# A change to a kernel

A Trainium2 kernel in raw Bass. Each change is traced through the code before it is run; then its result is given, and at the end why.

## The inputs

From the reference program:

~~~python
D_MODEL = 1024
BATCH = 1
SEQ = 512
DEPTH = 1
CHUNK = 64
Q_BLOCK = 128
ROPE_THETA = 10000.0
EPS = 1e-6
GN_EPS = 1e-5
NEG_BIG = -1e30
A_HEADS = 8
A_HEAD_DIM = 64
IDX_HEADS = 8
IDX_DIM = 64
TOPK_MAX = 256
A_WIDTH = A_HEADS * A_HEAD_DIM
R_HEADS = 4
R_QK_DIM = 128
R_V_DIM = 256
R_WIDTH = R_HEADS * R_V_DIM
D_FF = 2816
PLE_DIM = 256
IN_SPLITS = (
    A_HEADS * A_HEAD_DIM,
    A_HEAD_DIM,
    A_HEAD_DIM,
    IDX_HEADS * IDX_DIM,
    IDX_DIM,
    IDX_HEADS,
    R_HEADS * R_QK_DIM,
    R_HEADS * R_QK_DIM,
    R_HEADS * R_V_DIM,
    R_HEADS * R_V_DIM,
    D_MODEL,
    D_MODEL,
)
IN_WIDTH = sum(IN_SPLITS)
N_MIXERS = 4
NORM_EPS = 1e-6
GLA_HEADS = 4
GLA_DK = D_MODEL // 2
GLA_DV = D_MODEL
GLA_RANK = 16
GLA_TAU = 16.0
GLA_CHUNK = 64
GLA_IN = 2 * GLA_DK + 2 * GLA_DV + GLA_RANK
RWKV_HEAD = 64
RWKV_HEADS = D_MODEL // RWKV_HEAD
RWKV_DECAY_RANK = 64
RWKV_A_RANK = 64
RWKV_GATE_RANK = 128
RWKV_GN_EPS = 64e-5
RWKV_SHIFT_MIXES = 6
SB_HEADS = 16
def setup_inputs(seed=0):
    out = dict(first_inputs(seed))
    for name, value in second_inputs(seed + 1).items():
        if name != "x":
            out[name + "_2"] = value
    return out
def setup_inputs(seed=0):
    import zlib
    import numpy as np
    out = dict(_drawn_inputs(seed))
    spreads = {}
    factors = {'ffn1_norm': 3.48,
     'ret_gn': 4.979,
     'ffn2_norm': 3.613,
     'ple_norm': 31.231,
     'l0_gla_out_norm_2': 5.097,
     'l0_norm2_2': 4.155,
     'l0_ffn_conv_b_2': 4.284,
     'final_norm_2': 8.376}
    for name, (base, spread) in spreads.items():
        noise = np.random.default_rng([zlib.crc32(name.encode()), seed]).standard_normal(out[name].shape)
        drawn = base * np.exp(spread * noise) if base else spread * noise
        out[name] = jnp.asarray(drawn.astype(out[name].dtype))
    for name, factor in factors.items():
        out[name] = (out[name] * factor).astype(out[name].dtype)
    return out
~~~

## The kernel

This version passes the check below. Parts that the changes do not touch are left out, as marked.

~~~python
from contextlib import ExitStack
import numpy as np
import concourse.bass as bass
from concourse import mybir
F32 = mybir.dt.float32
F32R = mybir.dt.float32r
I32 = mybir.dt.int32
ALU = mybir.AluOpType
ACT = mybir.ActivationFunctionType
AX_X = mybir.AxisListType.X
P = 128
S = 512
NT = S // P
D = 1024
KD = D // P
FF = 2816
KF = FF // P
CHUNK = 64
TOPK = min(256, S // 4)
TOPK_STEPS = 8
A_HEADS, A_DIM = 8, 64
AVW = A_DIM + A_HEADS
R_HEADS, R_QK, R_V = 4, 128, 256
G_HEADS, G_DK, G_DV, G_RANK, G_TAU = 4, 128, 256, 16, 16.0
PLE = 256
NORM_EPS, GN_EPS = 1e-6, 1e-5
NEG_BIG = -1e30
SCORE_MAX = 3.0e38
TAKEN = -3.0e38
RING = 4
BANKS = 4
SLAB = 8 * P
DOWN_SLABS = 3
DOWN_LAST = (KF - 2 * 8) * P
TWO_PI = 2.0 * np.pi
PI_A = 6.28125
PI_B = float(np.float32(np.floor((TWO_PI - PI_A) * 2 ** 21) / 2 ** 21))
PI_C = float(np.float32(TWO_PI - PI_A - PI_B))
PI_MAX = 3.1415925
VECTORS = [("ffn1_norm", KD), ("mix_norm", KD), ("ret_gn", KD), ("ffn2_norm", KD), ("ple_norm", KD),
           ("final_norm", KD), ("l0_norm1", KD), ("gla_out_norm", KD), ("l0_norm2", KD), ("final_norm_2", KD),
           ("b_alpha", 4), ("conv_w0", 2 * KF), ("conv_w1", 2 * KF), ("conv_w2", 2 * KF), ("conv_b", 2 * KF)]
COL = {name: sum(n for _, n in VECTORS[:i]) for i, (name, _) in enumerate(VECTORS)}
NCOLS = sum(n for _, n in VECTORS)
C_ID, C_MASK, C_INV_A, C_INV_R, C_SGN_A, C_SGN_R, NCONST = 0, P, P + CHUNK, P + CHUNK + 1, P + CHUNK + 2, P + CHUNK + 3, P + CHUNK + 4
MIX = [("rg", 0, 0),
# ... lines 47 to 90 left out
PLE_STEPS = [("pgate", 0), ("pgate", 1), ("pproj", 0), ("pproj", 1)] + [("pgate", m) for m in range(2, KD)]
GLA = [("alow",), ("gv", 0), ("alpha",), ("gk", 0), ("cum",), ("gq", 0), ("gpre", 0), ("gv", 1), ("gsc", 0),
# ... lines 93 to 99 left out
PROJECTS = {"avw": (1, 1), "rv": (2, 2), "rg": (1, 1), "kk": (1, 1), "iq": (1, 1), "rq": (1, 1), "rk": (1, 1),
# ... lines 101 to 103 left out
GATES = ("rg", "ga", "gb", "pgate", "gr")
ROPE = ("kk", "iq", "aq", "rq", "rk")
class Plan:
    def __init__(self):
        self.slabs = self.tiles = self.mids = 0
        self.release = []
        self.width = []
        self.first = {}
    def up(self, name):
        self.first[name] = (self.slabs, self.tiles)
        for _ in range(2 * KF):
            self.tiles += 1
            self.release.append(("tile", self.tiles))
            self.width.append(SLAB)
        self.slabs += 2 * KF
    def down(self, name):
        self.first[name] = (self.slabs, self.tiles)
        for _ in range(KD):
            self.tiles += 1
            for s in range(DOWN_SLABS - 1):
                self.mids += 1
                self.release.append(("mid", self.mids))
                self.width.append(SLAB)
            self.release.append(("tile", self.tiles))
            self.width.append(DOWN_LAST)
        self.slabs += KD * DOWN_SLABS
    def steps(self, name, steps):
        self.first[name] = (self.slabs, self.tiles)
        for step in steps:
            slabs, tiles = PROJECTS.get(step[0], (0, 0))
            self.first[step] = (self.slabs, self.tiles)
            self.tiles += tiles
            for _ in range(slabs):
                self.release.append(("tile", self.tiles))
                self.width.append({"avw": KD * AVW, "alow": KD * G_RANK}.get(step[0], SLAB))
            self.slabs += slabs
def layer_program(nc, A, out):
    plan = Plan()
# ... lines 142 to 150 left out
    N = plan.slabs
    with ExitStack() as ctx:
        def sb(name, shape, dt=F32, on=ctx):
            return on.enter_context(nc.sbuf_tensor(name, shape, dt))
        def sem(name):
            return ctx.enter_context(nc.semaphore(name))
# ... lines 157 to 162 left out
        tmp = sb("tmp", [P, 6, S])
        side = sb("side", [P, 2, S])
        ssum = sb("ssum", [P, S])
        rstd = sb("rstd", [P, S])
        ones = sb("ones", [P, P])
        cols = sb("cols", [P, NCOLS])
        consts = sb("consts", [P, NCONST])
        eps = sb("eps", [P, 2])
        rstd_tok = sb("rstd_tok", [P, NT])
        small = sb("small", [P, 176])
        gate_t, up_t, sq = tmp[:, 0:2, :], tmp[:, 2:4, :], tmp[:, 4:6, :]
        gres, ssum2 = side[:, 0, :], side[:, 1, :]
        pt = sq
        cos_a, sin_a = side[:, 0, :], side[:, 1, :]
        neg_max, row_sum, row_max, row_inv = (small[:, c:c + 16] for c in (16, 32, 64, 80))
        v_mean = small[:, 56:64]
        top8 = small[:, 168:176]
        head_sq, head_root, head_x, head_rstd = (small[:, c:c + 16] for c in (96, 112, 128, 144))
        ident = consts[:, C_ID:C_ID + P]
        with ExitStack() as region:
            hid_hi = sb("hid_hi", [P, KF, S], F32R, region)
            hid_lo = sb("hid_lo", [P, KF, S], F32R, region)
        with ExitStack() as region:
            yr_hi = sb("yr_hi", [P, KD, S], F32R, region)
            yr_lo = sb("yr_lo", [P, KD, S], F32R, region)
# ... lines 188 to 191 left out
                bias = sb("bias", [P, NT * (NT + 1) // 2 * P], F32, inner)
# ... lines 193 to 230 left out
        acc = ctx.enter_context(nc.psum_tensor("acc", [P, BANKS, S], F32))
        aux = ctx.enter_context(nc.psum_tensor("aux", [P, 4, S], F32))
# ... lines 233 to 245 left out
        tile_freed = sem("tile_freed")
        u_hi_ready = sem("u_hi_ready")
        u_ready = sem("u_ready")
        sq_ready = sem("sq_ready")
        sq_added = sem("sq_added")
        stat_done = sem("stat_done")
        ms2_ready = sem("ms2_ready")
        root_ready = sem("root_ready")
        rstd_ready = sem("rstd_ready")
        dve_step = sem("dve_step")
# ... lines 256 to 284 left out
        ry_done = sem("ry_done")
        ry_sq = sem("ry_sq")
        ry_sum = sem("ry_sum")
        var_ready = sem("var_ready")
        ry_freed = sem("ry_freed")
        yr_ready = sem("yr_ready")
        split_in = sem("split_in")
        split_hi = sem("split_hi")
        split_ready = sem("split_ready")
        p_split = sem("p_split")
        h_updated = sem("h_updated")
        out_ready = sem("out_ready")
        al_ln = sem("al_ln")
        al_ready = sem("al_ready")
        gd_ready = sem("gd_ready")
        ge_ready = sem("ge_ready")
        gqk_ready = sem("gqk_ready")
        gke_done = sem("gke_done")
        gke_ready = sem("gke_ready")
        gs_done = sem("gs_done")
        gsc_ready = sem("gsc_ready")
        gkv_done = sem("gkv_done")
        gst_ready = sem("gst_ready")
        go_sq = sem("go_sq")
        gon_ready = sem("gon_ready")
        gt_done = sem("gt_done")
        branch_b = [gated_b[:, :], side[:, 0, :], side[:, 1, :], ssum[:, :]]
        SQ = [0, 8, 16, 24, 32, 48, 56, 64]
# ... lines 313 to 329 left out
        FFNS = 3
        def nth(steps, step):
            return steps.index(step)
        def gates_before(step):
            before = {"rg": 1, "ga": 1, "gb": 1, "pgate": 2, "gr": 2}[step[0]]
            return before * KF + nth(gate_steps, step)
# ... lines 336 to 339 left out
        TABLES = [(C_INV_A, 0.25, cos_a, None), (C_INV_A, 0.0, sin_a, C_SGN_A),
                  (C_INV_R, 0.25, up_t[:, 0, :], None), (C_INV_R, 0.0, up_t[:, 1, :], C_SGN_R)]
        GATES_FFN = [0, KF + nth(gate_steps, ("pgate", 0)), 2 * KF + len(gate_steps)]
# ... lines 343 to 345 left out
        def probs_of(b, hd):
            n = (b + 1) * P
            return probs[:, probs_at[b] + hd * n:probs_at[b] + (hd + 1) * n]
        def state_bank(c):
            at = (c // 2) % 2 * G_DV
            return aux[:, c // 4 * 2 + c % 2, at:at + G_DV]
        def blk(b):
            return slice(b * P, (b + 1) * P)
        def load_count(n):
            return 16 * (n // RING + 1)
        block = ctx.enter_context(nc.Block())
        @block.sync
        def _(sp):
            def load(n, src):
                if n >= RING:
                    sp.wait_ge(lo_ready, n - RING + 1)
                sp.dma_start(w_raw[:, n % RING, 0:plan.width[n]], src).then_inc(raw_loaded[n % RING], 16)
            def load_up(name, w, first=0):
                n0 = plan.first[name][0]
                with sp.Fori(first // RING, 2 * KF // RING) as i:
                    for j in range(RING):
                        sp.wait_ge(lo_ready, i * RING + (n0 + j - RING + 1))
                        sp.dma_start(w_raw[:, (n0 + j) % RING, :], w[i * RING + j]).then_inc(raw_loaded[(n0 + j) % RING], 16)
            def load_down(name, w):
                n0 = plan.first[name][0]
                with sp.Fori(0, 2) as i:
                    for j in range(4 * DOWN_SLABS):
                        width, at = plan.width[n0 + j], (j % DOWN_SLABS) * SLAB
                        sp.wait_ge(lo_ready, i * (4 * DOWN_SLABS) + (n0 + j - RING + 1))
                        sp.dma_start(w_raw[:, (n0 + j) % RING, 0:width],
                                     w[i * 4 + j // DOWN_SLABS][:, at:at + width]).then_inc(raw_loaded[(n0 + j) % RING], 16)
# ... lines 377 to 390 left out
            def load_mix(upto):
                while loaded[0] < min(upto, mix_end):
                    n = loaded[0]
                    load(n, A["w_avw"] if n == avw else A["w_mix"][n - mix0 - (n > avw)])
                    loaded[0] += 1
# ... lines 396 to 398 left out
            for step in MIX:
                n, t = plan.first[step]
                load_mix(n + 6)
                if step[0] in ROPE:
                    z = nth(rope_steps, step)
                    half = 64 if step[0] in ("rq", "rk") else 32
                    sp.wait_ge(tile_freed, t + 1)
                    for g in range(P // half):
                        to, of = g * half, (g ^ 1) * half
                        sp.dma_start(up_t[to:to + half, z % 2, :], gate_t[of:of + half, z % 2, :]).then_inc(swapped[z % 2], 16)
                if step == ("rot", "kk"):
                    sp.wait_ge(rope_ready, 1)
                    for rows in (slice(0, 64), slice(64, 128)):
                        sp.dma_start(ikd[rows, :], wts[0:64, 0:S]).then_inc(keys_copied, 16)
                        sp.dma_start(akd[rows, :], wts[64:128, 0:S]).then_inc(keys_copied, 16)
                if step[0] == "ry" and step[1] + 1 < R_HEADS:
                    sp.wait_ge(rw_ready, NT * (step[1] + 1))
                    sp.dma_start(dec[:, :], A["decay"][step[1] + 1]).then_inc(dec_loaded, 16)
            load_up("up2", A["w_up2"])
            load_down("down2", A["w_down2"])
            ple0 = plan.first["ple"][0]
            for n in range(ple0, ple0 + 4):
                load(n, A["w_ple"][n - ple0])
            sp.wait_ge(tile_done, plan.first["ple"][1])
            sp.dma_start(p_raw[:, :, :], A["pT"]).then_inc(ple_loaded, 16)
            for n in range(ple0 + 4, plan.first["gla"][0]):
                load(n, A["w_ple"][n - ple0])
            gla0 = plan.first["gla"][0]
            load(gla0, A["w_alow"])
            for n in range(gla0 + 1, gla0 + RING):
                load(n, A["w_gla"][n - gla0 - 1])
            sp.wait_ge(h_updated, KD)
            sp.dma_start(walpha[0:G_RANK, :], A["w_alpha"]).then_inc(ple_loaded, 16)
            for n in range(gla0 + RING, plan.first["up3"][0]):
                load(n, A["w_gla"][n - gla0 - 1])
            load_up("up3", A["w_up3"])
            load_down("down3", A["w_down3"])
            for c in range(KD):
                sp.wait_ge(out_ready, c + 1)
                sp.dma_start(out[c], h[:, c, :]).then_inc(out_stored, 16)
            sp.wait_ge(out_stored, 16 * KD)
        @block.gpsimd
        def _(pool):
            pool.memset(ones[:, :], 1.0).then_inc(consts_set, 1)
            pool.memset(eps[:, 0:1], NORM_EPS).then_inc(consts_set, 1)
            pool.memset(eps[:, 1:2], GN_EPS).then_inc(consts_set, 1)
            def lo_part(slot, width, count):
                pool.wait_ge(hi_ready, count)
                pool.tensor_tensor(w_lo[:, slot, 0:width], w_raw[:, slot, 0:width], w_hi[:, slot, 0:width].bitcast(F32),
                                   ALU.subtract).then_inc(lo_ready, 1)
            def lo_run(n0, n1):
                rounds = (n1 - n0) // RING
                if rounds:
                    with pool.Fori(0, rounds) as i:
                        for j in range(RING):
                            lo_part((n0 + j) % RING, SLAB, i * RING + (n0 + j + 1))
                for n in range(n0 + rounds * RING, n1):
                    lo_part(n % RING, SLAB, n + 1)
            def lo_down(n0):
                with pool.Fori(0, 2) as i:
                    for j in range(4 * DOWN_SLABS):
                        lo_part((n0 + j) % RING, plan.width[n0 + j], i * (4 * DOWN_SLABS) + (n0 + j + 1))
            def rotate(of):
# ... lines 462 to 465 left out
                x, y = gate_t[:, z % 2, :], up_t[:, z % 2, :]
                pool.wait_ge(tile_freed, plan.first[of][1] + 1)
                if kind in ("rq", "rk") and of[1]:
                    pool.wait_ge(rs_done, NT * of[1])
# ... lines 470 to 472 left out
                pool.wait_ge(swapped[z % 2], 16 * sum(2 if s[0] in ("rq", "rk") else 4 for s in rope_steps[z % 2:z + 1:2]))
                pool.tensor_tensor(y, y, sin, ALU.mult).then_inc(rotated, 1)
                pool.wait_ge(rotated, z + 1)
                pool.tensor_tensor(dst, dst, y, ALU.add).then_inc(rope_ready, 1)
            def at(name):
                return plan.first[name][0]
# ... lines 479 to 481 left out
            for step in MIX:
# ... lines 483 to 486 left out
                if step[0] == "rv":
                    for i in range(2):
                        pool.wait_ge(mean_ready, 2 * step[1] + i + 1)
                        part, mean = rv[:, step[1] % 2, 2 * i:2 * i + 2, :], v_mean[:, 4 * (step[1] % 2) + 2 * i:4 * (step[1] % 2) + 2 * i + 2]
                        pool.tensor_tensor(part, part, mean.unsqueeze(2).to_broadcast([P, 2, R_V]), ALU.add).then_inc(rv_ready, 1)
                if step[0] == "rlo":
                    for half in range(2):
                        pool.wait_ge(split_hi, nth(split_steps, (step, half)) + 1)
                        c = 2 * step[1] + half
                        pool.tensor_tensor(yr_lo[:, c, :], y_sq[:, half, :], yr_hi[:, c, :].bitcast(F32), ALU.subtract).then_inc(yr_ready, 1)
                if step[0] == "rot":
                    rotate(step[1:])
            lo_run(at("up2"), at("down2"))
            lo_down(at("down2"))
            lo_run(at("ple"), at("gla"))
            lo_part(at("gla") % RING, plan.width[at("gla")], at("gla") + 1)
            lo_run(at("gla") + 1, at("down3"))
            lo_down(at("down3"))
        @block.scalar
        def _(act):
            done = [0]
            def hi_part(slot, width, count, used):
                act.wait_ge(raw_loaded[slot], count)
                if used is not None:
                    act.wait_ge(used[0], used[1])
                act.activation(w_hi[:, slot, 0:width], w_raw[:, slot, 0:width], ACT.Copy).then_inc(hi_ready, 1)
            def split_slabs(upto):
                while done[0] < min(upto, N):
                    n = done[0]
                    used = None
                    if n >= RING:
                        kind, count = plan.release[n - RING]
                        used = (tile_done if kind == "tile" else slab_used, count)
                    hi_part(n % RING, plan.width[n], load_count(n), used)
                    done[0] += 1
            def norm_chunk(k, c, gain, tile=None):
                if tile is not None:
                    act.wait_ge(tile_freed, tile + 1)
                if gain is not None:
                    act.activation(u_hi[:, c, :], h[:, c, :], ACT.Copy, scale=gain).then_inc(u_hi_ready, 1)
                e = SQ[k] + c
                if e >= 2:
                    act.wait_ge(sq_added, e - 1)
                act.activation(sq[:, e % 2, :], h[:, c, :], ACT.Square).then_inc(sq_ready, 1)
            def root(k):
                act.wait_ge(stat_done, k + 1)
                act.activation(sq[:, 1, :], aux[:, 0, :], ACT.Sqrt, bias=eps[:, 0:1], scale=1.0 / D).then_inc(root_ready, 1)
            def ffn_up(f, name):
                n0, t0 = plan.first[name]
                def pair(b, i2, i4, split_a, split_b):
                    split_a()
                    act.wait_ge(tile_freed, i4 + (t0 + 2 * b + 1))
                    act.activation(gate_t[:, b, :], gate_t[:, b, :], ACT.Silu).then_inc(gate_act, 1)
                    act.wait_ge(prod_ready, i2 + (f * KF + b + 1))
                    act.activation(hid_hi[:, i2 + b, :], up_t[:, b, :], ACT.Copy).then_inc(prod_hi, 1)
                    split_b()
                rounds = KF // 2
                with act.Fori(0, rounds - 1) as i:
                    for b in range(2):
                        def ahead(j):
                            n = n0 + RING + j
                            hi_part(n % RING, SLAB, i * 16 + load_count(n), (tile_done, i * 4 + (t0 + j + 1)))
                        pair(b, i * 2, i * 4, lambda: ahead(2 * b), lambda: ahead(2 * b + 1))
                done[0] = n0 + 4 * rounds
                for b in range(2):
                    p = 2 * (rounds - 1) + b
                    pair(b, 2 * (rounds - 1), 4 * (rounds - 1), lambda: split_slabs(n0 + 2 * p + 5), lambda: split_slabs(n0 + 2 * p + 6))
            def conv_up(f, name):
                n0, t0 = plan.first[name]
                def conv_col(vector, i2, p, part):
                    return cols[:, bass.ds(i2 + (COL[vector] + part * KF + p), 1)]
                def last_tap(part, dst, i2, p):
                    act.wait_ge(tile_freed, i2 * 2 + (t0 + 2 * p + part + 1))
                    act.activation(dst, (z_gate, z_up)[part][:, 2:2 + S], ACT.Identity, scale=conv_col("conv_w2", i2, p, part),
                                   bias=conv_col("conv_b", i2, p, part)).then_inc(conv_tap, 1)
                def hidden_hi(i2, p):
                    act.wait_ge(prod_ready, i2 + (f * KF + p + 1))
                    act.activation(hid_hi[:, i2 + p, :], conv_v, ACT.Copy).then_inc(prod_hi, 1)
                def gate(i2, p):
                    act.wait_ge(conv_done, i2 * 2 + (2 * p + 1))
                    act.activation(y_gate[p % 2], y_gate[p % 2], ACT.Silu).then_inc(gate_act, 1)
                def pair(i2, p, split_a, split_b, first=False):
                    last_tap(0, y_gate[p % 2], i2, p)
                    split_a()
                    if not first:
                        hidden_hi(i2, p - 1)
                    last_tap(1, y_up, i2, p)
                    split_b()
                    gate(i2, p)
                pair(0, 0, lambda: split_slabs(n0 + RING + 1), lambda: split_slabs(n0 + RING + 2), True)
                rounds = KF // 2 - 1
                with act.Fori(0, rounds) as i:
                    for p in (1, 2):
                        def ahead(j):
                            n = n0 + RING + j
                            hi_part(n % RING, SLAB, i * 16 + load_count(n), (tile_done, i * 4 + (t0 + j + 1)))
                        pair(i * 2, p, lambda: ahead(2 * p), lambda: ahead(2 * p + 1))
                done[0] = n0 + RING + 2 * (2 * rounds + 1)
                pair(0, KF - 1, lambda: split_slabs(n0 + RING + 2 * KF - 1), lambda: split_slabs(n0 + RING + 2 * KF))
                hidden_hi(0, KF - 1)
            def ffn_down(name, k, gain):
                n0, t0 = plan.first[name]
                for m in range(KD):
                    if m < KD - 1:
                        split_slabs(n0 + DOWN_SLABS * (m + 1) + RING)
                    norm_chunk(k, m, gain(m), t0 + m)
                    if m == KD - 1:
                        split_slabs(n0 + DOWN_SLABS * (m + 1) + RING)
                    if name == "down1" and 1 <= m <= len(TABLES):
                        table(m - 1)
            def table(i):
                dst, scale = TABLES[i][2:]
                act.wait_ge(angle_ready, i + 1)
                act.activation(dst, gate_t[:, 1, :], ACT.Sin, scale=1.0 if scale is None else consts[:, scale:scale + 1]).then_inc(table_ready, 1)
            def split_to_hi(step, half, dst, src):
                act.wait_ge(split_in, nth(made_steps, (step, half)) + 1)
                act.activation(dst, src, ACT.Copy).then_inc(split_hi, 1)
            def col(name, c):
                return cols[:, COL[name] + c:COL[name] + c + 1]
            split_slabs(1)
            act.wait_ge(vec_loaded, 16)
            for c in range(KD):
                act.wait_ge(x_loaded[c], 16)
                act.activation(u_hi[:, c, :], h[:, c, :], ACT.Copy, scale=col("ffn1_norm", c)).then_inc(u_hi_ready, 1)
            split_slabs(2)
            for c in range(KD):
# ... lines 613 to 620 left out
            ffn_down("down1", 1, lambda m: col("mix_norm", m))
            act.wait_ge(stat_done, 2)
            act.activation(small[:, 0:NT], aux[:, 1, 0:NT], ACT.Sqrt, bias=eps[:, 0:1], scale=1.0 / D)
            act.activation(sq[:, 1, :], aux[:, 0, :], ACT.Sqrt, bias=eps[:, 0:1], scale=1.0 / D).then_inc(root_ready, 1)
# ... lines 625 to 683 left out
            def gla_squares(m):
                act.wait_ge(h_updated, m + 1)
                for e, scale in ((0, 1.0), (1, col("final_norm", m))):
                    act.wait_ge(sq_added, SQ[4] + 2 * m + e - 1)
                    act.activation(sq[:, e, :], h[:, m, :], ACT.Square, scale=scale).then_inc(sq_ready, 1)
            def gla_hi(c):
                act.wait_ge(h_updated, c + 1)
                act.activation(u_hi[:, c, :], h[:, c, :], ACT.Copy, scale=small[:, 48 + c:49 + c]).then_inc(u_hi_ready, 1)
# ... lines 692 to 715 left out
            for step in GLA:
# ... lines 717 to 730 left out
                elif kind == "gpre":
# ... lines 732 to 735 left out
                    act.activation(gate_t[:, 0, :], gcum[:, r, :], ACT.Exp, scale=1.0 / G_TAU).then_inc(ge_ready, 1)
                    act.activation(gate_t[:, 1, :], gcum[:, r, :], ACT.Exp, scale=-1.0 / G_TAU).then_inc(ge_ready, 1)
                    act.wait_ge(gd_ready, r + 1)
                    act.activation(up_t[:, 0, :], up_t[:, 0, :], ACT.Exp, scale=1.0 / G_TAU).then_inc(ge_ready, 1)
                elif kind == "gsc":
                    r = step[1]
                    act.wait_ge(gke_done, r + 1)
                    if r:
                        act.wait_ge(gkv_done, 7 * r)
                    act.activation(gket[:, :, :], aux[:, 3, :].rearrange("p (a b) -> p a b", a=NT), ACT.Copy).then_inc(gke_ready, 1)
                elif kind == "gout":
                    r = step[1]
# ... lines 748 to 754 left out
                    act.activation(head_root[:, NT * r:NT * (r + 1)], head_sq[:, NT * r:NT * (r + 1)], ACT.Sqrt,
                                   bias=eps[:, 0:1], scale=1.0 / G_DV).then_inc(root_ready, 1)
                elif kind == "gr":
                    act.wait_ge(tile_freed, t + 1)
                    act.activation(gkq[:, step[1] % 2, :], gkq[:, step[1] % 2, :], ACT.Silu).then_inc(gate_act, 1)
                elif kind == "gt":
                    split_to_hi(step, 0, gy_hi[:, step[1], :], up_t[:, step[1] % 2, :])
                elif kind == "gwout":
                    norm_chunk(5, step[1], col("l0_norm2", step[1]), t)
                split_slabs(n + PROJECTS.get(kind, (0, 0))[0] + RING)
            root(9)
            conv_up(2, "up3")
            ffn_down("down3", 6, lambda m: None)
            root(10)
        @block.vector
        def _(dve):
            step_no = [0]
            def link(ins):
                step_no[0] += 1
                ins.then_inc(dve_step, 1)
                dve.wait_ge(dve_step, step_no[0])
            def col(name, c):
                return cols[:, COL[name] + c:COL[name] + c + 1]
            def norm_chunk(k, c, gain):
                if gain is not None:
                    u_lo_chunk(k, c, gain)
                e = SQ[k] + c
                dve.wait_ge(sq_ready, e + 1)
                add_squares(ssum, e, c == 0)
            def u_lo_chunk(k, c, gain):
                dve.wait_ge(u_hi_ready, KD * k + c + 1)
                dve.scalar_tensor_tensor(u_lo[:, c, :], h[:, c, :], gain, u_hi[:, c, :].bitcast(F32),
                                         ALU.mult, ALU.subtract).then_inc(u_ready, 1)
            def add_squares(total, e, first):
                if first:
                    dve.tensor_copy(total[:, :], sq[:, e % 2, :]).then_inc(sq_added, 1)
                else:
                    dve.wait_ge(sq_added, e)
                    dve.tensor_tensor(total[:, :], total[:, :], sq[:, e % 2, :], ALU.add).then_inc(sq_added, 1)
            def inverse_root(dst, ms, scale, epsilon, x, root):
                link(dve.tensor_scalar(x, ms, scale, epsilon, ALU.mult, ALU.add))
                return newton(dst, x, root)
            def newton(dst, x, root):
                link(dve.reciprocal(root, root))
                link(dve.tensor_tensor(x, x, root, ALU.mult))
                link(dve.tensor_tensor(x, x, root, ALU.mult))
                link(dve.tensor_scalar(x, x, -0.5, 1.5, ALU.mult, ALU.add))
                return dve.tensor_tensor(dst, x, root, ALU.mult)
            def rstd_of_norm(roots, count):
                dve.wait_ge(root_ready, roots)
                inverse_root(rstd[:, :], aux[:, 0, :], 1.0 / D, NORM_EPS, sq[:, 0, :], sq[:, 1, :]).then_inc(rstd_ready, 1)
                dve.wait_ge(rstd_ready, count)
            def ffn_up(f, name):
                t0 = plan.first[name][1]
                with dve.Fori(0, KF // 2) as i:
                    for b in range(2):
                        dve.wait_ge(tile_done, i * 4 + (t0 + 2 * b + 1))
                        dve.tensor_tensor(gate_t[:, b, :], acc[:, (t0 + 2 * b) % BANKS, :], rstd[:, :], ALU.mult).then_inc(tile_freed, 1)
                        dve.wait_ge(tile_done, i * 4 + (t0 + 2 * b + 2))
                        dve.tensor_tensor(up_t[:, b, :], acc[:, (t0 + 2 * b + 1) % BANKS, :], rstd[:, :], ALU.mult).then_inc(tile_freed, 1)
                        dve.wait_ge(gate_act, i * 2 + (GATES_FFN[f] + b + 1))
                        dve.wait_ge(tile_freed, i * 4 + (t0 + 2 * b + 2))
                        dve.tensor_tensor(up_t[:, b, :], gate_t[:, b, :], up_t[:, b, :], ALU.mult).then_inc(prod_ready, 1)
                        dve.wait_ge(prod_hi, i * 2 + (f * KF + b + 1))
                        dve.tensor_tensor(hid_lo[:, i * 2 + b, :], up_t[:, b, :], hid_hi[:, i * 2 + b, :].bitcast(F32),
                                          ALU.subtract).then_inc(hid_ready, 1)
            def conv_up(f, name):
                t0 = plan.first[name][1]
                dve.memset(z_gate[:, 0:2], 0.0)
                dve.memset(z_up[:, 0:2], 0.0)
                def conv_col(vector, i2, p, part):
                    return cols[:, bass.ds(i2 + (COL[vector] + part * KF + p), 1)]
                def evict(part, i2, p):
                    c = 2 * p + part
                    dve.wait_ge(tile_done, i2 * 2 + (t0 + c + 1))
                    if p:
                        dve.wait_ge(conv_done, i2 * 2 + (c - 1))
                    dve.tensor_tensor((z_gate, z_up)[part][:, 2:2 + S], acc[:, (t0 + c) % BANKS, :], rstd[:, :], ALU.mult).then_inc(tile_freed, 1)
                def taps(part, y, i2, p):
                    z, c = (z_gate, z_up)[part], 2 * p + part
                    dve.wait_ge(conv_tap, i2 * 2 + (c + 1))
                    dve.scalar_tensor_tensor(y, z[:, 1:1 + S], conv_col("conv_w1", i2, p, part), y, ALU.mult, ALU.add).then_inc(conv_step, 1)
                    dve.wait_ge(conv_step, i2 * 2 + (c + 1))
                    dve.scalar_tensor_tensor(y, z[:, 0:S], conv_col("conv_w0", i2, p, part), y, ALU.mult, ALU.add).then_inc(conv_done, 1)
                def product(i2, p):
                    dve.wait_ge(gate_act, i2 + (GATES_FFN[f] + p + 1))
                    dve.wait_ge(conv_done, i2 * 2 + (2 * p + 2))
                    if p:
                        dve.wait_ge(hid_ready, i2 + (2 * KF + 2 + p))
                    dve.tensor_tensor(conv_v, y_gate[p % 2], y_up, ALU.mult).then_inc(prod_ready, 1)
                def hidden_lo(i2, p):
                    dve.wait_ge(prod_hi, i2 + (f * KF + p + 1))
                    dve.tensor_tensor(hid_lo[:, i2 + p, :], conv_v, hid_hi[:, i2 + p, :].bitcast(F32), ALU.subtract).then_inc(hid_ready, 1)
                def pair(i2, p):
                    evict(0, i2, p)
                    taps(1, y_up, i2, p - 1)
                    product(i2, p - 1)
                    evict(1, i2, p)
                    taps(0, y_gate[p % 2], i2, p)
                    hidden_lo(i2, p - 1)
                evict(0, 0, 0)
                evict(1, 0, 0)
                taps(0, y_gate[0], 0, 0)
                with dve.Fori(0, KF // 2 - 1) as i:
                    for p in (1, 2):
                        pair(i * 2, p)
                pair(0, KF - 1)
                taps(1, y_up, 0, KF - 1)
                product(0, KF - 1)
                hidden_lo(0, KF - 1)
            def table(i):
                inv, quarter = TABLES[i][:2]
                angle, turns = gate_t[:, 1, :], rstd[:, :]
                if i == 0:
                    dve.wait_ge(pos_loaded, 16)
                    dve.wait_ge(consts_loaded, 16)
                else:
                    dve.wait_ge(table_ready, i)
                link(dve.tensor_scalar(angle, gate_t[:, 0, :].bitcast(I32), consts[:, inv:inv + 1], None, ALU.mult))
                link(dve.tensor_scalar(turns.bitcast(I32), angle, 1.0 / TWO_PI, quarter, ALU.mult, ALU.add))
                link(dve.tensor_copy(turns, turns.bitcast(I32)))
                for part in (PI_A, PI_B, PI_C):
                    link(dve.scalar_tensor_tensor(angle, turns, -part, angle, ALU.mult, ALU.add))
                link(dve.tensor_scalar(angle, angle, quarter * TWO_PI, PI_MAX, ALU.add, ALU.min))
                dve.tensor_scalar(angle, angle, -PI_MAX, None, ALU.max).then_inc(angle_ready, 1)
            def ffn_down(name, k, gain, half):
                t0 = plan.first[name][1]
                for m in range(KD):
                    dve.wait_ge(tile_done, t0 + m + 1)
                    dve.scalar_tensor_tensor(h[:, m, :], acc[:, (t0 + m) % BANKS, :], half, h[:, m, :],
                                             ALU.mult, ALU.add).then_inc(tile_freed, 1)
                    norm_chunk(k, m, gain(m))
                    if name == "down1" and m < len(TABLES):
                        table(m)
            def lo_part(step, half, dst, src, hi):
                dve.wait_ge(split_hi, nth(split_steps, (step, half)) + 1)
                dve.tensor_tensor(dst, src, hi.bitcast(F32), ALU.subtract).then_inc(split_ready, 1)
            dve.wait_ge(vec_loaded, 16)
            for c in range(KD):
                u_lo_chunk(0, c, col("ffn1_norm", c))
            for c in range(KD):
                norm_chunk(0, c, None)
            rstd_of_norm(1, 1)
            ffn_up(0, "up1")
# ... lines 899 to 904 left out
            for step in MIX:
# ... lines 906 to 910 left out
                if kind == "avw":
                    dve.tensor_tensor(y_sq[0:AVW, 0, :], bank[0:AVW, :], rstd[0:AVW, :], ALU.mult).then_inc(tile_freed, 1)
                elif kind == "avt":
                    dve.wait_ge(avt_done, 1)
# ... lines 915 to 1047 left out
            def ple_add(m):
                dve.wait_ge(gate_act, gates_before(("pgate", m)) + 1)
                link(dve.tensor_tensor(gate_t[:, m % 2, :], gate_t[:, m % 2, :], proj[:, m, :], ALU.mult))
                dve.tensor_tensor(h[:, m, :], h[:, m, :], gate_t[:, m % 2, :], ALU.add).then_inc(h_updated, 1)
            def gla_lo(c):
                dve.wait_ge(u_hi_ready, KD * 4 + c + 1)
                dve.scalar_tensor_tensor(u_lo[:, c, :], h[:, c, :], small[:, 48 + c:49 + c], u_hi[:, c, :].bitcast(F32),
                                         ALU.mult, ALU.subtract).then_inc(u_ready, 1)
            def ple_squares(m):
                for e, total in ((0, ssum), (1, ssum2)):
                    dve.wait_ge(sq_ready, SQ[4] + 2 * m + e + 1)
                    add_squares(total, SQ[4] + 2 * m + e, m == 0)
# ... lines 1060 to 1100 left out
            for step in GLA:
# ... lines 1102 to 1163 left out
                elif kind == "gout":
                    r = step[1]
                    for i in range(2):
                        dve.wait_ge(tile_done, t + i + 1)
                        dve.tensor_copy(go[:, r, 2 * i:2 * i + 2, :], acc[:, (t + i) % BANKS, :].rearrange("p (a b) -> p a b", a=2)).then_inc(tile_freed, 1)
                elif kind == "gn":
                    r = step[1]
                    four = slice(NT * r, NT * (r + 1))
                    dve.wait_ge(root_ready, 11 + r)
                    link(inverse_root(head_rstd[:, four], head_sq[:, four], 1.0 / G_DV, NORM_EPS, head_x[:, four], head_root[:, four]))
                    for tt in range(NT):
                        ins = dve.tensor_scalar(go[:, r, tt, :], go[:, r, tt, :], head_rstd[:, NT * r + tt:NT * r + tt + 1], None, ALU.mult)
                    ins.then_inc(gon_ready, 1)
                elif kind == "gr":
                    if step[1] == 0:
                        dve.wait_ge(gqk_ready, G_HEADS)
                    dve.tensor_tensor(gkq[:, step[1] % 2, :], bank, rstd[:, :], ALU.mult).then_inc(tile_freed, 1)
                elif kind == "gt":
                    c = step[1]
                    dve.wait_ge(gt_done, c + 1)
                    dve.wait_ge(gate_act, gates_before(("gr", c)) + 1)
                    dve.scalar_tensor_tensor(up_t[:, c % 2, :], aux[:, 2 + c % 2, :], col("gla_out_norm", c), gkq[:, c % 2, :],
                                             ALU.mult, ALU.mult).then_inc(split_in, 1)
                    lo_part(step, 0, gy_lo[:, c, :], up_t[:, c % 2, :], gy_hi[:, c, :])
                elif kind == "gwout":
                    m = step[1]
                    dve.tensor_tensor(h[:, m, :], bank, h[:, m, :], ALU.add).then_inc(tile_freed, 1)
                    norm_chunk(5, m, col("l0_norm2", m))
            rstd_of_norm(15, 6)
            conv_up(2, "up3")
            ffn_down("down3", 6, lambda m: None, 1.0)
            rstd_of_norm(16, 7)
            for c in range(KD):
                dve.scalar_tensor_tensor(h[:, c, :], h[:, c, :], col("final_norm_2", c), rstd[:, :], ALU.mult, ALU.mult).then_inc(out_ready, 1)
        @block.tensor
        def _(pe):
            free_when = {}
            def claim(bank):
                if bank in free_when:
                    pe.wait_ge(*free_when[bank])
            def slabs_ready(n):
                pe.wait_ge(lo_ready, n + 1)
            def free_bank(t):
                if t >= BANKS:
                    pe.wait_ge(tile_freed, t - BANKS + 1)
                return acc[:, t % BANKS, :]
            def mm3(o, w, x_hi, x_lo, first, last):
                slot, columns = w
                pe.matmul(o, w_lo[:, slot, columns], x_hi, start=first, stop=False)
                pe.matmul(o, w_hi[:, slot, columns], x_lo, start=False, stop=False)
                return pe.matmul(o, w_hi[:, slot, columns], x_hi, start=False, stop=last)
            def sums(k):
                pe.wait_ge(sq_added, SQ[k + 1])
                claim(0)
                last = pe.matmul(aux[:, 0, :], ones[:, :], ssum[:, :], start=True, stop=True)
                if k == 4:
                    claim(1)
                    pe.matmul(aux[:, 1, :], ones[:, :], ssum2, start=True, stop=True)
                if k in (1, 4):
                    claim(1 if k == 1 else 2)
                    for i, total in enumerate((ssum, ssum2) if k == 4 else (ssum,)):
                        for tt in range(NT):
                            last = pe.matmul(aux[:, 1 if k == 1 else 2, i * NT + tt:i * NT + tt + 1], total[:, blk(tt)], ones[:, 0:1], start=True, stop=True)
                last.then_inc(stat_done, 1)
                for bank in range(3):
                    free_when[bank] = (rstd_ready, k + 1)
            def fm_tile(t, blocks, x_hi, x_lo, ready=None):
                o = free_bank(t)
                seen = None
                for k, (n, b) in enumerate(blocks):
                    if n != seen:
                        slabs_ready(n)
                        seen = n
                    if ready is not None:
                        pe.wait_ge(*ready(k))
                    last = mm3(o, (n % RING, blk(b)), x_hi[:, k, :], x_lo[:, k, :], k == 0, k == len(blocks) - 1)
                last.then_inc(tile_done, 1)
            def token_tiles(t, n, width, per_tile, per_slab):
                for i in range(NT // per_tile):
# ... lines 1243 to 1253 left out
            def ffn_up(k, name):
                n0, t0 = plan.first[name]
                for j in range(RING):
                    fm_tile(t0 + j, [(n0 + j, b) for b in range(KD)], u_hi, u_lo, (lambda c: (u_ready, KD * k + c + 1)) if j == 0 else None)
                    if j == (1 if k == 0 else 0):
                        sums(k)
                with pe.Fori(1, 2 * KF // RING) as i:
                    for j in range(RING):
                        pe.wait_ge(lo_ready, i * RING + (n0 + j + 1))
                        pe.wait_ge(tile_freed, i * RING + (t0 + j - BANKS + 1))
                        for b in range(KD):
                            last = mm3(acc[:, (t0 + j) % BANKS, :], ((n0 + j) % RING, blk(b)), u_hi[:, b, :], u_lo[:, b, :], b == 0, b == KD - 1)
                        last.then_inc(tile_done, 1)
            def ffn_down(f, name):
                n0, t0 = plan.first[name]
                with pe.Fori(0, 2) as i:
                    for m in range(4):
                        o = acc[:, (t0 + m) % BANKS, :]
                        pe.wait_ge(tile_freed, i * 4 + (t0 + m - BANKS + 1))
                        for k in range(KF):
                            j = DOWN_SLABS * m + k // 8
                            if k % 8 == 0:
                                pe.wait_ge(lo_ready, i * (4 * DOWN_SLABS) + (n0 + j + 1))
                            if k == 0 or k >= KF - 4:
                                pe.wait_ge(hid_ready, HIDDEN[f] - KF + max(k + 1, KF - 4))
                            last = mm3(o, ((n0 + j) % RING, blk(k % 8)), hid_hi[:, k, :], hid_lo[:, k, :], k == 0, k == KF - 1)
                            if k % 8 == 7:
                                last.then_inc(slab_used, 1)
                        last.then_inc(tile_done, 1)
            HIDDEN = [KF, 2 * KF, 3 * KF + 2]
# ... lines 1284 to 1363 left out
                    def turn(g):
                        parity, kt = groups[g]
                        claim((base + g) % 2)
                        if parity == 0 and kt == 0:
                            pe.wait_ge(p_ready, A_HEADS * (nth(attend_steps, step) + 1))
                        for i in range(4):
                            last = pe.transpose(aux[:, (base + g) % 2, blk(i)], probs_of(b, 2 * i + parity)[:, blk(kt)], ident)
                        last.then_inc(pt_done, 1)
                        free_when[(base + g) % 2] = (pt_ready, base + g + 1)
# ... lines 1373 to 1403 left out
            for step in GLA:
# ... lines 1405 to 1439 left out
                elif kind == "gkv":
# ... lines 1441 to 1443 left out
                    for c in range(7):
                        tt, rows = c // 2, slice((c % 2) * CHUNK, (c % 2 + 1) * CHUNK)
                        bank = c // 4 * 2 + c % 2
                        if c in (0, 1, 4, 5):
                            claim(bank)
                        pe.matmul(state_bank(c), gket[rows, tt, :], gvt[rows, r % 2, tt, :], start=True, stop=True).then_inc(gkv_done, 1)
                        free_when[bank] = (gst_ready, 7 * r + c + 1)
                elif kind == "gout":
# ... lines 1452 to 1467 left out
                    c = step[1]
                    pe.wait_ge(gon_ready, c // 2 + 1)
                    claim(2 + c % 2)
                    for tt in range(NT):
                        last = pe.transpose(aux[:, 2 + c % 2, blk(tt)], go[:, c // 2, tt, blk(c % 2)], ident)
                    last.then_inc(gt_done, 1)
                    free_when[2 + c % 2] = (split_in, nth(made_steps, (step, 0)) + 1)
                elif kind == "gwout":
                    fm_tile(t, [(n, b) for b in range(KD)], gy_hi, gy_lo,
                            (lambda c: (split_ready, nth(lo_steps, (("gt", c), 0)) + 1)) if step[1] == 0 else None)
            ffn_up(5, "up3")
            ffn_down(2, "down3")
            sums(6)
def _blocks(w):
    k, m = w.shape
    return w.reshape(k // P, P, m // P, P).transpose(2, 1, 0, 3).reshape(m // P, P, k)
def _moving(w):
    k, m = w.shape
    return w.reshape(k // P, P, m).transpose(1, 0, 2).reshape(P, k // P * m)
def _pairs(a, b):
    return np.stack([_blocks(a), _blocks(b)], 1).reshape(-1, P, a.shape[0])
def _halves(w):
    return _moving(w).reshape(P, 2, SLAB).transpose(1, 0, 2)
def _shape_constants():
    consts = np.zeros((P, NCONST), np.float32)
# ... lines 1493 to 1505 left out
def kernel(**inputs):
# ... lines 1507 to 1517 left out
    tiles = {k: _blocks(z[k]) for k in ("aq", "iq", "rq", "rk", "rg", "ga", "gb", "kk")}
# ... lines 1519 to 1545 left out
    def columns(v):
        return v.reshape(-1, P).T
# ... lines 1548 to 1575 left out
    for name, v in arrays.items():
        v = np.ascontiguousarray(v)
        feeds[f"in_{name}"] = v
        A[name] = nc.dram_tensor(f"in_{name}", v.shape, mybir.dt.from_np(v.dtype), kind="ExternalInput").ap()
    out = nc.dram_tensor("out_xT", (KD, P, S), F32, kind="ExternalOutput").ap()
# ... lines 1581 to 1584 left out
~~~

## The check

Each version is built for the chip and then run in the instruction-level simulator with its race detector on. The run must end, and the outputs must be finite and agree with the reference within bounds. A version can fail by a data race, a semaphore race, a deadlock, NaN or inf, wrong values, a read of memory that it has not written, or a refusal by the build. The simulator fills memory that was never written with NaN and refuses most reads of bytes that still belong to an earlier tile.

## Change 1, to the kernel above

~~~diff
--- before.py
+++ after.py
@@ -29,6 +29,8 @@
 TAKEN = -3.0e38
 RING = 4
 BANKS = 4
+POOL_OUT = (0, 1)
+OUT_ORDER = (2, 3, 0, 4, 5, 1, 6, 7)
 SLAB = 8 * P
 DOWN_SLABS = 3
 DOWN_LAST = (KF - 2 * 8) * P
@@ -172,6 +174,7 @@
         small = sb("small", [P, 176])
         gate_t, up_t, sq = tmp[:, 0:2, :], tmp[:, 2:4, :], tmp[:, 4:6, :]
         gres, ssum2 = side[:, 0, :], side[:, 1, :]
+        diag = side[:, 1, :]
         pt = sq
         cos_a, sin_a = side[:, 0, :], side[:, 1, :]
         neg_max, row_sum, row_max, row_inv = (small[:, c:c + 16] for c in (16, 32, 64, 80))
@@ -294,6 +297,11 @@
         p_split = sem("p_split")
         h_updated = sem("h_updated")
         out_ready = sem("out_ready")
+        out_pool = sem("out_pool")
+        diag_ready = sem("diag_ready")
+        rstd_spread = sem("rstd_spread")
+        rstd_copied = sem("rstd_copied")
+        gained = sem("gained")
         al_ln = sem("al_ln")
         al_ready = sem("al_ready")
         gd_ready = sem("gd_ready")
@@ -433,8 +441,11 @@
                 load(n, A["w_gla"][n - gla0 - 1])
             load_up("up3", A["w_up3"])
             load_down("down3", A["w_down3"])
-            for c in range(KD):
-                sp.wait_ge(out_ready, c + 1)
+            for i, c in enumerate(OUT_ORDER):
+                if c in POOL_OUT:
+                    sp.wait_ge(out_pool, POOL_OUT.index(c) + 1)
+                else:
+                    sp.wait_ge(out_ready, sum(1 for o in OUT_ORDER[:i + 1] if o not in POOL_OUT))
                 sp.dma_start(out[c], h[:, c, :]).then_inc(out_stored, 16)
             sp.wait_ge(out_stored, 16 * KD)
         @block.gpsimd
@@ -502,6 +513,10 @@
             lo_part(at("gla") % RING, plan.width[at("gla")], at("gla") + 1)
             lo_run(at("gla") + 1, at("down3"))
             lo_down(at("down3"))
+            pool.wait_ge(gained, len(POOL_OUT))
+            pool.wait_ge(rstd_copied, 1)
+            for c in POOL_OUT:
+                pool.tensor_tensor(h[:, c, :], h[:, c, :], rstd[:, :], ALU.mult).then_inc(out_pool, 1)
         @block.scalar
         def _(act):
             done = [0]
@@ -589,6 +604,11 @@
                 for m in range(KD):
                     if m < KD - 1:
                         split_slabs(n0 + DOWN_SLABS * (m + 1) + RING)
+                    if name == "down3" and m == KD - 1:
+                        act.wait_ge(sq_ready, SQ[6] + len(POOL_OUT))
+                        for c in POOL_OUT:
+                            act.activation(h[:, c, :], h[:, c, :], ACT.Copy, scale=col("final_norm_2", c)).then_inc(gained, 1)
+                        act.activation(small[:, 4:5], eps[:, 0:1], ACT.Sqrt)
                     norm_chunk(k, m, gain(m), t0 + m)
                     if m == KD - 1:
                         split_slabs(n0 + DOWN_SLABS * (m + 1) + RING)
@@ -765,7 +785,10 @@
             root(9)
             conv_up(2, "up3")
             ffn_down("down3", 6, lambda m: None)
-            root(10)
+            act.wait_ge(stat_done, 11)
+            act.activation(small[:, 0:NT], aux[:, :, 0], ACT.Sqrt, bias=eps[:, 0:1], scale=1.0 / D).then_inc(root_ready, 1)
+            act.wait_ge(rstd_spread, 1)
+            act.activation(rstd[:, :], acc[:, 0, :], ACT.Copy).then_inc(rstd_copied, 1)
         @block.vector
         def _(dve):
             step_no = [0]
@@ -883,7 +906,8 @@
                     dve.wait_ge(tile_done, t0 + m + 1)
                     dve.scalar_tensor_tensor(h[:, m, :], acc[:, (t0 + m) % BANKS, :], half, h[:, m, :],
                                              ALU.mult, ALU.add).then_inc(tile_freed, 1)
-                    norm_chunk(k, m, gain(m))
+                    if name != "down3" or m < KD - 1:
+                        norm_chunk(k, m, gain(m))
                     if name == "down1" and m < len(TABLES):
                         table(m)
             def lo_part(step, half, dst, src, hi):
@@ -1192,9 +1216,16 @@
             rstd_of_norm(15, 6)
             conv_up(2, "up3")
             ffn_down("down3", 6, lambda m: None, 1.0)
-            rstd_of_norm(16, 7)
-            for c in range(KD):
-                dve.scalar_tensor_tensor(h[:, c, :], h[:, c, :], col("final_norm_2", c), rstd[:, :], ALU.mult, ALU.mult).then_inc(out_ready, 1)
+            dve.wait_ge(stat_done, 11)
+            link(dve.tensor_scalar(small[:, 8:8 + NT], aux[:, :, 0], 1.0 / D, NORM_EPS, ALU.mult, ALU.add))
+            dve.wait_ge(root_ready, 16)
+            link(newton(rstd_tok[:, :], small[:, 8:8 + NT], small[:, 0:NT]))
+            dve.tensor_tensor(diag.rearrange("p (a b) -> p a b", a=NT), ident.unsqueeze(1).to_broadcast([P, NT, P]),
+                              rstd_tok[:, :].unsqueeze(2).to_broadcast([P, NT, P]), ALU.mult).then_inc(diag_ready, 1)
+            dve.wait_ge(rstd_spread, 1)
+            for c in OUT_ORDER:
+                if c not in POOL_OUT:
+                    dve.scalar_tensor_tensor(h[:, c, :], h[:, c, :], col("final_norm_2", c), acc[:, 0, :], ALU.mult, ALU.mult).then_inc(out_ready, 1)
         @block.tensor
         def _(pe):
             free_when = {}
@@ -1227,6 +1258,17 @@
                 last.then_inc(stat_done, 1)
                 for bank in range(3):
                     free_when[bank] = (rstd_ready, k + 1)
+            def final_sums():
+                pe.wait_ge(sq_added, SQ[7] - 1)
+                for tt in range(NT):
+                    pe.matmul(aux[:, tt, 0:1], ssum[:, blk(tt)], ones[:, 0:1], start=True, stop=False)
+                pe.wait_ge(sq_ready, SQ[7])
+                for tt in range(NT):
+                    last = pe.matmul(aux[:, tt, 0:1], sq[:, (SQ[7] - 1) % 2, blk(tt)], ones[:, 0:1], start=False, stop=True)
+                last.then_inc(stat_done, 1)
+                pe.wait_ge(tile_freed, plan.tiles)
+                pe.wait_ge(diag_ready, 1)
+                pe.matmul(acc[:, 0, :], ones[:, :], diag[:, :], start=True, stop=True).then_inc(rstd_spread, 1)
             def fm_tile(t, blocks, x_hi, x_lo, ready=None):
                 o = free_bank(t)
                 seen = None
@@ -1477,7 +1519,7 @@
                             (lambda c: (split_ready, nth(lo_steps, (("gt", c), 0)) + 1)) if step[1] == 0 else None)
             ffn_up(5, "up3")
             ffn_down(2, "down3")
-            sums(6)
+            final_sums()
 def _blocks(w):
     k, m = w.shape
     return w.reshape(k // P, P, m // P, P).transpose(2, 1, 0, 3).reshape(m // P, P, k)
~~~

### Trace

1. The hunks, in order.
- `POOL_OUT = (0, 1)`, `OUT_ORDER = (2, 3, 0, 4, 5, 1, 6, 7)`.
- `diag = side[:, 1, :]`, [128, 512], the bytes of `ssum2`.
- Five new semaphores: `out_pool`, `diag_ready`, `rstd_spread`, `rstd_copied`, `gained`.
- SP: stores in `OUT_ORDER`, waiting on `out_pool` or `out_ready`.
- Pool: `h[:, 0:2] *= rstd` after `gained`, `rstd_copied`.
- ACT `ffn_down`: at m = 7 of down3, gains on h chunks 0 and 1, and a Sqrt into `small[:, 4:5]`.
- ACT tail: `root(10)` replaced by Sqrt of `aux[:, :, 0]` into `small[:, 0:4]`, then a copy `acc[:, 0, :]` to `rstd`.
- DVE `ffn_down`: no `norm_chunk` for m = 7 of down3.
- DVE tail: reads `aux[:, :, 0]`, writes `small[:, 8:12]`, `rstd_tok`, `diag`; six output products read `acc[:, 0, :]`.
- PE: `final_sums` writes `aux[:, tt, 0:1]` (four banks) and `acc[:, 0, :]`; it replaces `sums(6)`.

2. SP counts. `out_ready` waits: c=2 →1, c=3 →2, c=4 →3, c=5 →4, c=6 →5, c=7 →6. DVE increments in the order 2, 3, 4, 5, 6, 7, six in all, each wait matching its chunk. `out_pool`: c=0 →1, c=1 →2, from Pool in that order. `out_stored` still ends at 128. No count is unreachable.

3. Square counts. SQ[6] = 56, SQ[7] = 64. ACT squares m = 0..7 bring `sq_ready` to 57..64. DVE adds m = 0..6 bring `sq_added` to 57..63. PE waits `sq_added >= 63`, met. ACT at m = 7 has e = 63 and waits `sq_added >= 62`, the add of e = 61 that last read `sq[:, 1, :]`; it then writes `sq[:, 1, :]`. PE reads `sq[:, 63 % 2 = 1, ...]` after `sq_ready >= 64`. The sum over ssum plus the last chunk is complete.

4. Gains on ACT. Could the in-place scale of h chunks 0 and 1 overtake their Square? `act.wait_ge(sq_ready, SQ[6] + len(POOL_OUT))` is 58, the Square of m = 1, and that Square came after `tile_freed` for its tile. With gain None, DVE's `norm_chunk` reads only `sq` and `ssum`, not `h`. Pool reads these chunks behind `gained >= 2`. The squares were taken before the gain, as the norm needs. `col` is defined later in the block but before `ffn_down` is called.

5. The Sqrt into `small[:, 4:5]`. It reads `eps[:, 0:1]`, long set. None of the printed names covers column 4 (`neg_max` starts at 16, `small[:, 0:NT]` ends at 3), and the later Sqrt writes columns 0 to 3, disjoint bytes. Uses of `small` in the left-out lines cannot be checked.

6. `final_sums` accumulation. `aux` is [128, 4, 512] fp32, so 2 KiB per tt, one bank each. Each group has its own `start=True` in its own bank, so no group clears another's bits. Stationary [128, 128], moving [128, 1], output 128 tokens × 1. No `claim` is made; were earlier readers of aux finished? The readers of bank 0 at norm 5 precede `rstd_ready` 6, which DVE waits on before conv_up; the gt readers of banks 2 and 3 precede it in DVE's stream. PE waits `sq_added >= 63`, incremented by DVE far later, with many same-engine waits between. Ordered.

7. Readers of `aux[:, :, 0]`. PE increments `stat_done` to 11 on its last matmul (the removed `root(10)` also waited for 11). Then:
- ACT: `act.wait_ge(stat_done, 11)`, then Sqrt reading `aux[:, :, 0]`, banks 0 to 3 of aux, all 128 partitions.
- DVE: `dve.wait_ge(stat_done, 11)`, then `link(dve.tensor_scalar(small[:, 8:8 + NT], aux[:, :, 0], ...))`, the same four banks and partitions.

Does anything order the two? DVE's `dve.wait_ge(root_ready, 16)` stands after its read. In the removed `rstd_of_norm(16, 7)` the wait on `root_ready` came before DVE read `aux[:, 0, :]`, so ACT's read had completed. ACT waits on nothing from DVE here. One increment releases both engines at once. The Trainium skill, "PSUM — Partial Sum Buffer", states that two engines on the same bank and quadrant at once raise the collision error, ScalarE read against VectorE read included, and that colliding readers mostly get wrong data. The two reads are unordered: a PSUM bank conflict.

8. Newton step. `newton` overwrites `small[:, 0:4]` (reciprocal) after `root_ready >= 16`, the count the old code used. x in `small[:, 8:12]` is linked. `rstd_tok` is linked before the `diag` product. Shapes are all [128, 4].

9. `diag`. DVE writes `side[:, 1, :]` as [128, 4, 128] = ident[p, b] × rstd_tok[p, a]. Both inputs are SBUF from partition 0. Earlier users of those bytes (`ssum2`, `sin_a`, `branch_b`) lie before norm 5; where `y_gate`, `y_up` and `conv_v` live is left out. The matmul gives acc[m, a·128+b] = rstd_tok[b, a], the rstd of token a·128+b on every partition, N = 512. PE waits `diag_ready >= 1` and `tile_freed >= plan.tiles`, so the last eviction from `acc` has finished. Values are right.

10. Readers of `acc[:, 0, :]`. PE increments `rstd_spread` to 1. Then:
- ACT: `act.wait_ge(rstd_spread, 1)`, `act.activation(rstd[:, :], acc[:, 0, :], ACT.Copy)`, the whole bank.
- DVE: `dve.wait_ge(rstd_spread, 1)`, then six `scalar_tensor_tensor` with `acc[:, 0, :]` as second input.

Does DVE wait for `rstd_copied`? Only Pool does. ACT has no wait on `out_ready`. Both engines stream 512 columns of the same bank on all four quadrants starting from the same increment, the whole-bank overlap the same page reports as mostly wrong data. A second unordered pair. Operand legality holds: one PSUM tensor input per DVE instruction, and Pool touches SBUF only.

11. The write of `rstd` by ACT. Its last readers were DVE's conv_up evictions, which precede `diag_ready` and so `rstd_spread`. Pool reads it behind `rstd_copied >= 1`. The two Pool products touch different chunks of h, so the second needs nothing from the first.

12. Cycles. ACT's tail needs `stat_done` 11 (PE needs ACT's `sq_ready` 64, issued earlier), then `rstd_spread` (PE needs `diag_ready`, DVE needs `root_ready` 16, issued earlier by ACT). The chain runs forward; no hang.

13. Weighing. Counts, accumulation groups, values and SBUF hand-overs close. Two places remain where ScalarE and VectorE read one PSUM bank with no semaphore between them. First met is step 7, `aux[:, :, 0]` after `stat_done` 11; second is step 10, `acc[:, 0, :]` after `rstd_spread`. Both lack an ordering edge on every schedule. The remaining doubt is whether the race detector counts a read against a read in PSUM; the Trainium skill does not say how the simulator treats it, but it names the pair a collision. The forecast is a bank conflict reported as a data race at the aux reads.

Verdict before the run: it fails with a data race (chance of passing: 17 in 100).

### Result

The version failed with a data race.

~~~text
PsumBankConflict: PSUM bank conflict (core 0): Activation READ(aux) and the earlier DVE READ(aux) both use PSUM bank 4, partitions 0-31, and nothing orders them: the earlier instruction is DVE instruction #1212 and engine Activation is only synchronized with DVE instructions through #1211.
Prior Instruction I-5105 : DVE TensorScalarPtr wait:S[stat_done]>=11 out=[dt.float32@small_set+8:[[176, 128], [1, 4]]] in=[dt.float32@aux_set:[[2048, 128], [512, 4]], 0.0009765625, 0.000001] op0=AluOpType.mult reverse0=False op1=AluOpType.add reverse1=False apply_transpose=False is_tensor_scalar_addr=False is_scalar_tensor_tensor=False is_tensor_tensor_scan=False negate_second_output=False  update:S[dve_step]++1
Current Instruction I-3013 : ACT Activation wait:S[stat_done]>=11 out=[dt.float32@small_set:[[176, 128], [1, 4]]] in=[dt.float32@aux_set:[[2048, 128], [512, 4]], dt.float32@eps_set:[[2, 128], [1, 1]], 0.0009765625, 0] func=ActivationFunctionType.Sqrt  update:S[root_ready]++1
~~~

## Trying a fix

Step 7 found this: ACT I-3013 and DVE I-5105 both read aux after stat_done 11, colliding in bank 4; DVE must await root_ready 16 first. Step 10 found the same slip at acc[:, 0, :], where DVE must await rstd_copied.

~~~diff
--- before.py
+++ after.py
@@ -1218,10 +1218,10 @@
             ffn_down("down3", 6, lambda m: None, 1.0)
             dve.wait_ge(stat_done, 11)
+            dve.wait_ge(root_ready, 16)
             link(dve.tensor_scalar(small[:, 8:8 + NT], aux[:, :, 0], 1.0 / D, NORM_EPS, ALU.mult, ALU.add))
-            dve.wait_ge(root_ready, 16)
             link(newton(rstd_tok[:, :], small[:, 8:8 + NT], small[:, 0:NT]))
             dve.tensor_tensor(diag.rearrange("p (a b) -> p a b", a=NT), ident.unsqueeze(1).to_broadcast([P, NT, P]),
                               rstd_tok[:, :].unsqueeze(2).to_broadcast([P, NT, P]), ALU.mult).then_inc(diag_ready, 1)
-            dve.wait_ge(rstd_spread, 1)
+            dve.wait_ge(rstd_copied, 1)
             for c in OUT_ORDER:
                 if c not in POOL_OUT:
~~~

ACT's Sqrt carries the increment of root_ready to 16, and its copy carries rstd_copied, so both DVE reads start after the ACT read has finished. The second wait still follows PE's write, because ACT waits for rstd_spread. ACT waits on no DVE output product, so no cycle arises, and no count changes. Left-out uses of small or side could still hide a fault, which weighs little. Chance of passing: 88 in 100.

The patched version passed the check.

The run confirms that with both edits the simulator has nothing to report; the patched version was not run on a chip. The moved wait on `root_ready` cures the aux fault by ordering the two reads. The `rstd_copied` edit was not run alone, so its need is not proven by a run. Given up: DVE's `tensor_scalar` no longer overlaps ACT's Sqrt, nor its six products ACT's copy. The kept `dve.wait_ge(stat_done, 11)` is now redundant.

## Why change 1 failed

The rule that decides the case comes from the Trainium skill, "PSUM — Partial Sum Buffer": two engines on one bank and quadrant at once collide, read against read included. In the kernel before the change, `rstd_of_norm` waited on `root_ready` before `inverse_root` read `aux[:, 0, :]`, so ACT's read had finished.

A run on a chip could go wrong too: where the reads overlap, that page reports status 1004 and says that colliding readers mostly get wrong data, less of it for smaller footprints (not run on a chip).

The trace in hindsight. Steps 7 and 10 hold by the code, and step 7 decided the result. The result settles step 13's doubt: the detector counts a read against a read in PSUM. Step 10's pair is not in the message of the failing run, and the patched version orders it through `rstd_copied`. Steps 5 and 9 rested on left-out lines (uses of `small`, the places of `y_gate`, `y_up`, `conv_v`) and said so. Step 6's ordering of earlier `aux` readers covered only printed lines, and step 8 took `root_ready` 16 from the removed call.

To carry over. When a change moves one engine's PSUM access ahead of a wait, or releases two engines on the same semaphore value, check whether both touch the same bank and quadrant. Two accesses there by different engines, two reads included, need semaphore waits that order them, or else separate banks or quadrants.
